# Two-layer modulated transformer trunk with gated feed-forward, pooling and latent attention

A Trainium2 kernel in Tile, and a series of changes to it. Each change is traced through the code, then its result is given.

The kernel keeps the activations in eight resident tiles `x[0]` to `x[7]`, features on partitions and 512 tokens along the row, and runs two layers of FFN, mixer and FFN. Each FP32 weight unit is loaded into a `raw` slot and split by ScalarE and VectorE (GpSimd in place of VectorE for the first six units) into F32R `hi` and `lo` tiles, and `mm3` sums three TensorE products per block in a PSUM bank. `prep` loads units in the order of the list `units`, and pools with fixed slot counts (`raw` 6, `hi` 7, `lo` 7, `act` 39, eight banks) hold the tiles. Norm and pooling steps are placed among the matmuls by `later` and `tick`, which run a hook once the estimated time in `clock` has passed. The framework tracks reads and writes of tiles and generates the semaphores that order the engines.

## The inputs

The reference program's inputs, by name, type and shape:

~~~text
x: float32 [1, 512, 1024]
c: float32 [1, 1024]
positions: int32 [1, 512]
ada_w: float32 [2, 1024, 9216]
ada_b: float32 [2, 9216]
ffn1_norm: float32 [2, 1024]
ffn1_w_gate: float32 [2, 1024, 2816]
ffn1_w_up: float32 [2, 1024, 2816]
ffn1_w_down: float32 [2, 2816, 1024]
mix_norm: float32 [2, 1024]
w_in: float32 [2, 1024, 1216]
pool_w: float32 [2, 4, 128, 128]
pool_scale: float32 [2, 512]
q_a_norm: float32 [2, 384]
w_q_b: float32 [2, 384, 768]
kv_a_norm: float32 [2, 256]
w_kv_b: float32 [2, 256, 1024]
w_out: float32 [2, 1024, 1024]
ffn2_norm: float32 [2, 1024]
ffn2_w_gate: float32 [2, 1024, 2816]
ffn2_w_up: float32 [2, 1024, 2816]
ffn2_w_down: float32 [2, 2816, 1024]
final_norm: float32 [1024]
~~~

## The kernel

This version passes the check below.

~~~python
import math
from contextlib import ExitStack
import numpy as np
import concourse.bass as bass
import concourse.tile as tile
from concourse import mybir
from concourse.masks import make_identity
from concourse._compat import with_exitstack
F32 = mybir.dt.float32
F32R = mybir.dt.float32r
BF16 = mybir.dt.bfloat16
I32 = mybir.dt.int32
AF = mybir.ActivationFunctionType
ALU = mybir.AluOpType
AX = mybir.AxisListType
P = 128
D = 1024
S = 512
L = 2
F = 2816
KD = D // P
NF = F // P
NH = 4
QL = 384
KVL = 256
EPS = 1e-6
SCALE = 1.0 / math.sqrt(192.0)
NEG = -1.0e30
V_ADAB = 0
V_N1 = 72
V_NM = 80
V_N2 = 88
V_QA = 96
V_KVA = 99
V_PS = 101
V_L = 105
V_FIN = 2 * V_L
V_INV = V_FIN + 8
NV = V_INV
PARTS = (7, 7, 8)
NW = 7
NRAW = 6
AHEAD = 4
NSW = 3
NXA = 4
MIX_UNITS = (
    [(n, 1024) for n in ("kv_in0", "kv_in1", "q_in0", "q_in1", "q_in2", "kr_in", "p_in3", "p_in2", "p_in1", "p_in0", "w_k", "w_v")]
    + [("w_pool", 512), ("w_qr", 768)]
    + [(f"wo_p{u}", 1024) for u in range(4)]
    + [("w_qn0", 768), ("w_qn1", 768)]
    + [(f"wo_a{u}", 1024) for u in range(4)]
)
MIX_OFF = {}
_o = 0
for _n, _w in MIX_UNITS:
    MIX_OFF[_n] = (_o, _w)
    _o += _w
MIX_W = _o
@with_exitstack
def trunk(ctx: ExitStack, tc: tile.TileContext, xT, c, pos, vec, cst, ada, wgu, wd, wmix, out):
    nc = tc.nc
    V, A, G, T = nc.vector, nc.scalar, nc.gpsimd, nc.tensor
    const = ctx.enter_context(tc.tile_pool(name="const", bufs=1))
    xp = ctx.enter_context(tc.tile_pool(name="xp", bufs=1))
    act = ctx.enter_context(tc.tile_pool(name="act", bufs=39))
    wp = ctx.enter_context(tc.tile_pool(name="wp", bufs=2))
    tmp = ctx.enter_context(tc.tile_pool(name="tmp", bufs=2))
    small = ctx.enter_context(tc.tile_pool(name="small", bufs=4))
    ps = ctx.enter_context(tc.tile_pool(name="ps", bufs=8, space=bass.MemoryType.PSUM))
    uid = [0]
    def nm(s):
        uid[0] += 1
        return f"{s}_{uid[0]}"
    def bank(s="b"):
        return ps.tile([P, S], F32, tag="bank", name=nm(s))
    def atile(s="a", dt=F32R):
        return act.tile([P, S], dt, tag="act", name=nm(s))
    def ttile(s="t"):
        return tmp.tile([P, S], F32, tag="tmp", name=nm(s), bufs=6)
    x = []
    for k in range(KD):
        xt = xp.tile([P, S], F32, name=f"x{k}", tag=f"x{k}")
        nc.sync.dma_start(xt, xT[k * P:(k + 1) * P, :])
        x.append(xt)
    vec_sb = const.tile([P, NV], F32, name="vec_sb")
    nc.sync.dma_start(vec_sb, vec)
    cst_sb = const.tile([P, 2], F32, name="cst_sb")
    nc.sync.dma_start(cst_sb, cst)
    c_sb = const.tile([P, D], F32, name="c_sb")
    nc.sync.dma_start(c_sb, c.to_broadcast([P, D]))
    A.activation(c_sb, c_sb, AF.Silu)
    ident = const.tile([P, P], F32, name="ident")
    make_identity(nc, ident)
    identb = const.tile([P, P], BF16, name="identb")
    V.tensor_copy(identb, ident)
    ones = const.tile([P, P], F32, name="ones")
    V.memset(ones, 1.0)
    negm = const.tile([P, P], F32, name="negm")
    V.memset(negm, 0.0)
    G.affine_select(out=negm, in_=negm, pattern=[[-1, P]], compare_op=ALU.is_ge,
                    fill=NEG, base=0, channel_multiplier=1)
    negb = const.tile([P, P], BF16, name="negb")
    V.tensor_copy(negb, negm)
    cnt_i = const.tile([P, 16], I32, name="cnt_i")
    G.iota(cnt_i, pattern=[[1, 16]], base=1, channel_multiplier=0)
    rcnt = const.tile([P, 16], F32, name="rcnt")
    V.tensor_copy(rcnt, cnt_i)
    V.reciprocal(rcnt, rcnt)
    magic = const.tile([P, 4], I32, name="magic")
    V.memset(magic, 0x5F3759DF + 1)
    sinT = const.tile([P, S], F32, name="sinT")
    cosT = const.tile([P, S], F32, name="cosT")
    def rope_tables():
        pos_i = tmp.tile([P, S], I32, name="pos_i", tag="tmp", bufs=6)
        nc.sync.dma_start(pos_i, pos.to_broadcast([P, S]))
        ang = ttile("ang")
        V.tensor_copy(ang, pos_i)
        V.tensor_scalar(ang, ang, cst_sb[:, 0:1], None, op0=ALU.mult)
        rk = ttile("rk")
        MAGIC = 12582912.0
        V.tensor_scalar(rk, ang, 1.0 / (2.0 * math.pi), MAGIC, op0=ALU.mult, op1=ALU.add)
        V.tensor_scalar(rk, rk, MAGIC, None, op0=ALU.subtract)
        C1 = 6.25
        C2 = 17.0 / 512.0
        C3 = 2.0 * math.pi - C1 - C2
        for cc in (C1, C2, C3):
            V.scalar_tensor_tensor(ang, rk, -cc, ang, op0=ALU.mult, op1=ALU.add)
        PI = 3.1415925
        V.tensor_scalar(ang, ang, PI, -PI, op0=ALU.min, op1=ALU.max)
        A.activation(sinT, ang, AF.Sin)
        V.tensor_scalar(sinT, sinT, cst_sb[:, 1:2], None, op0=ALU.mult)
        V.scalar_tensor_tensor(rk, ang, -1.0, ang, op0=ALU.mult, op1=ALU.max)
        V.tensor_scalar(rk, rk, -1.0, math.pi / 2, op0=ALU.mult, op1=ALU.add)
        A.activation(cosT, rk, AF.Sin)
    raw_mod = {}
    mods = {}
    ada_q = [(l, s, g, j) for l in range(L) for s in range(3) for g in range(12) for j in range(2)]
    def ada_block(l, s, g, j):
        if (l, s) not in raw_mod:
            raw_mod[(l, s)] = [small.tile([P, 8], F32, name=nm("rmod"), tag=f"rmod{i}", bufs=3) for i in range(3)]
        rm = raw_mod[(l, s)]
        w = wp.tile([P, D], F32, tag="raw", name=nm("ada"), bufs=NRAW)
        nc.sync.dma_start(w, ada[l, s, g, j])
        dst = rm[j][:, g:g + 1] if g < 8 else rm[2][:, 2 * (g - 8) + j:2 * (g - 8) + j + 1]
        junk = tmp.tile([P, D], BF16, name=nm("junk"), tag="junk", bufs=1)
        V.scalar_tensor_tensor(junk, w, 1.0, c_sb, op0=ALU.mult, op1=ALU.mult, accum_out=dst)
    def mod_tiles(l, s):
        if (l, s) not in mods:
            mods[(l, s)] = [small.tile([P, 8], F32, name=nm("mod"), tag=f"mod{i}", bufs=6) for i in range(3)]
        return mods[(l, s)]
    def ada_ss(l, s, ks):
        rm, (sh, am, _) = raw_mod[(l, s)], mod_tiles(l, s)
        b0 = l * V_L + V_ADAB + s * 24
        vn = l * V_L + (V_N1, V_NM, V_N2)[s]
        a, e = ks.start, ks.stop
        V.tensor_tensor(sh[:, ks], rm[0][:, ks], vec_sb[:, b0 + a:b0 + e], op=ALU.add)
        V.scalar_tensor_tensor(am[:, ks], rm[1][:, ks], 1.0, vec_sb[:, b0 + 8 + a:b0 + 8 + e], op0=ALU.add, op1=ALU.add)
        V.tensor_tensor(am[:, ks], am[:, ks], vec_sb[:, vn + a:vn + e], op=ALU.mult)
    def ada_gate(l, s):
        gt = mod_tiles(l, s)[2]
        b0 = l * V_L + V_ADAB + s * 24
        V.tensor_tensor(gt, raw_mod[(l, s)][2], vec_sb[:, b0 + 16:b0 + 24], op=ALU.add)
        if s != 1:
            V.tensor_scalar(gt, gt, 0.5, None, op0=ALU.mult)
    def ada_step(n=1, fine=False):
        for _ in range(n):
            if not ada_q:
                return
            l, s, g, j = ada_q.pop(0)
            ada_block(l, s, g, j)
            if fine and g < 8 and j == 1:
                ada_ss(l, s, slice(g, g + 1))
            elif (g, j) == (7, 1):
                ada_ss(l, s, slice(0, 8))
            if (g, j) == (11, 1):
                ada_gate(l, s)
    def ada_until(l, s, g):
        while ada_q and ada_q[0] <= (l, s, g, 1):
            ada_step()
    clock = [0.0]
    hooks = []
    def later(us, fn):
        hooks.append((clock[0] + us, len(hooks), fn))
    def tick():
        while hooks:
            h = min(hooks, key=lambda e: e[:2])
            if h[0] > clock[0]:
                return
            hooks.remove(h)
            h[2]()
    def mm(o, w, m, start, stop):
        n = m.shape[-1]
        per = 4 if w.dtype == F32 or (w.dtype == F32R and n < 256) else 1
        clock[0] += per * (n / 2400.0 + 0.0025)
        T.matmul(o, w, m, start=start, stop=stop)
    units = []
    for l in range(L):
        for s in range(3):
            if s == 1:
                for n, w in MIX_UNITS:
                    units.append((("m", l, n), wmix[l][:, MIX_OFF[n][0]:MIX_OFF[n][0] + w], w))
            else:
                f = 2 * l + (s == 2)
                c0 = 0
                for h, nf in enumerate(PARTS):
                    for cc in range(c0, c0 + nf):
                        for j in range(2):
                            units.append((("gu", f, cc, j), wgu[f, cc, j], 1024))
                    for d in range(KD):
                        units.append((("d", f, h, d), wd[f, d][:, c0 * P:(c0 + nf) * P], nf * P))
                    c0 += nf
    order = {u[0]: i for i, u in enumerate(units)}
    split = {}
    nxt = [0]
    def prep(upto, lo_eng=None):
        while nxt[0] <= min(upto, len(units) - 1):
            key, src, w = units[nxt[0]]
            raw = wp.tile([P, 1024], F32, tag="raw", name=nm("raw"), bufs=NRAW)
            nc.sync.dma_start(raw[:, :w], src)
            hi = wp.tile([P, 1024], F32R, tag="hi", name=nm("hi"), bufs=NW)
            lo = wp.tile([P, 1024], F32R, tag="lo", name=nm("lo"), bufs=NW)
            A.activation(hi[:, :w], raw[:, :w], AF.Copy)
            (lo_eng or V).tensor_tensor(lo[:, :w], raw[:, :w], hi[:, :w].bitcast(F32), op=ALU.subtract)
            split[key] = (hi, lo)
            nxt[0] += 1
    def weights(key, ahead=AHEAD):
        prep(order[key] + ahead)
        return split.pop(key)
    def mm3(blocks, before_hi=None, before_lo=None):
        n = len(blocks)
        for k, items in enumerate(blocks):
            if before_hi:
                before_hi(k)
            for o, wh, wl, ah, al in items:
                mm(o, wh, ah, k == 0, False)
            for o, wh, wl, ah, al in items:
                mm(o, wl, ah, False, False)
            tick()
        for k, items in enumerate(blocks):
            if before_lo:
                before_lo(k)
            for o, wh, wl, ah, al in items:
                mm(o, wh, al, False, k == n - 1)
            tick()
    def rsqrt(a, w):
        y = small.tile([P, 4], F32, name=nm("vy"), tag="vy")[:, :w]
        V.tensor_scalar(y.bitcast(I32), a.bitcast(I32), 1, -1, op0=ALU.logical_shift_right, op1=ALU.bitwise_xor)
        V.tensor_tensor(y.bitcast(I32), y.bitcast(I32), magic[:, :w], op=ALU.add)
        q = small.tile([P, 4], F32, name=nm("vq"), tag="vq")[:, :w]
        for _ in range(3):
            V.tensor_tensor(q, y, y, op=ALU.mult)
            V.scalar_tensor_tensor(q, q, -0.5, a, op0=ALU.mult, op1=ALU.mult)
            V.scalar_tensor_tensor(y, q, 1.5, y, op0=ALU.add, op1=ALU.mult)
        return y
    def rms_diag(acc, n, ts):
        nb = (ts.stop - ts.start) // P
        st = bank("st")
        for i in range(nb):
            mm(st[:, i * P:(i + 1) * P], acc[:, ts.start + i * P:ts.start + (i + 1) * P], ones, True, True)
        a = small.tile([P, 4], F32, name=nm("va"), tag="va")[:, :nb]
        V.tensor_scalar(a, st.rearrange("p (i j) -> p i j", j=P)[:, :nb, 0], 1.0 / n, EPS, op0=ALU.mult, op1=ALU.add)
        y = rsqrt(a, nb)
        dg = ttile("dg")[:, :nb * P]
        V.tensor_tensor(dg.rearrange("p (i j) -> p i j", j=P),
                        ident.unsqueeze(1).to_broadcast([P, nb, P]),
                        y.unsqueeze(2).to_broadcast([P, nb, P]), op=ALU.mult)
        return dg
    def rms_rows(dg):
        rb = bank("rb")[:, :dg.shape[-1]]
        mm(rb, ones, dg, True, True)
        return rb
    class Norm:
        def __init__(self, l, s):
            self.l, self.s = l, s
            self.acc = tmp.tile([P, S], F32, tag="acc", name=nm("acc"), bufs=1)
            self.hh = self.hl = None
            self.todo = {}
        def square(self, d, ts, eng):
            if d == 0:
                A.activation(self.acc[:, ts], x[0][:, ts], AF.Square)
                return
            sq = ttile("sq")
            A.activation(sq[:, ts], x[d][:, ts], AF.Square)
            eng.tensor_tensor(self.acc[:, ts], self.acc[:, ts], sq[:, ts], op=ALU.add)
        def do(self, ts, what):
            steps = self.todo[ts.start]
            if what not in steps:
                return
            while steps:
                name = next(iter(steps))
                steps.pop(name)()
                if name == what:
                    return
        def start(self, ts, delays=(1.9, 3.3, 0.3, 0.5, 4.7, 0.45)):
            d_st, d_rb, d_x, x_k, d_lo, lo_k = delays
            steps = self.todo[ts.start] = {}
            got = {}
            def st():
                got["dg"] = rms_diag(self.acc, D, ts)
                later(d_rb, lambda: self.do(ts, "rb"))
            def rb():
                got["rb"] = rms_rows(got["dg"])
                if self.hh is None:
                    self.hh = [atile("hh") for _ in range(KD)]
                    self.hl = [atile("hl") for _ in range(KD)]
                for k in range(KD):
                    later(d_x + x_k * k, lambda k=k: self.do(ts, ("hi", k)))
                for k in range(KD):
                    later(d_lo + lo_k * k, lambda k=k: self.do(ts, ("lo", k)))
            def hi(k):
                sh, am, _ = mods[(self.l, self.s)]
                if ts is ALL:
                    xa = got[k] = atile("xa", F32)
                else:
                    xa = got[k] = tmp.tile([P, 256], F32, tag="xa", name=nm("xa"), bufs=NXA)
                V.scalar_tensor_tensor(xa, x[k][:, ts], am[:, k:k + 1], got["rb"], op0=ALU.mult, op1=ALU.mult)
                A.activation(self.hh[k][:, ts], xa, AF.Identity, bias=sh[:, k:k + 1])
            def lo(k):
                sh = mods[(self.l, self.s)][0]
                V.scalar_tensor_tensor(self.hl[k][:, ts], got[k], sh[:, k:k + 1], self.hh[k][:, ts].bitcast(F32),
                                       op0=ALU.add, op1=ALU.subtract)
            steps["st"] = st
            steps["rb"] = rb
            for k in range(KD):
                steps[("hi", k)] = lambda k=k: hi(k)
                if k >= NXA - 1 and ("lo", k - NXA + 1) not in steps:
                    steps[("lo", k - NXA + 1)] = lambda k=k: lo(k - NXA + 1)
            for k in range(KD):
                if ("lo", k) not in steps:
                    steps[("lo", k)] = lambda k=k: lo(k)
            later(d_st, lambda: self.do(ts, "st"))
    def split_ps(o, ts=slice(0, S), sc=None, into=None):
        hi, lo = into if into is not None else (atile("sh"), atile("sl"))
        if sc is None:
            A.activation(hi[:, ts], o, AF.Copy)
            V.tensor_tensor(lo[:, ts], o, hi[:, ts].bitcast(F32), op=ALU.subtract)
        else:
            A.activation(hi[:, ts], o, AF.Copy, scale=sc)
            V.scalar_tensor_tensor(lo[:, ts], o, sc, hi[:, ts].bitcast(F32), op0=ALU.mult, op1=ALU.subtract)
        return hi, lo
    ALL = slice(0, S)
    HALVES = [slice(0, 256), slice(256, S)]
    def first_group(ws, nrm, token_sets):
        for ts in token_sets:
            n = ts.stop - ts.start
            os_ = [bank("fg")[:, :n] for _ in ws]
            nrm.do(ts, "rb")
            blocks = [[(o, w[0][:, k * P:(k + 1) * P], w[1][:, k * P:(k + 1) * P], nrm.hh[k][:, ts], nrm.hl[k][:, ts])
                       for o, w in zip(os_, ws)] for k in range(KD)]
            mm3(blocks, lambda k: nrm.do(ts, ("hi", k)), lambda k: nrm.do(ts, ("lo", k)))
            yield ts, os_
    def finish(nx, downs):
        for ts in HALVES:
            for d, product, add in downs:
                o = product(ts)
                add(o, ts)
                nx.square(d, ts, V)
            nx.start(ts)
    def ffn(l, s, nrm, token_sets, n_first, steps, end):
        f = 2 * l + (s == 2)
        c0 = 0
        for h, nf in enumerate(PARTS):
            hid = {}
            def evac(cc, og, ou, ts):
                if cc not in hid:
                    hid[cc] = (atile("gh"), atile("gl"))
                hi, lo = hid[cc]
                n = ts.stop - ts.start
                sg = ttile("sg")[:, :n]
                A.activation(sg, og, AF.Silu)
                V.tensor_tensor(sg, sg, ou, op=ALU.mult)
                A.activation(hi[:, ts], sg, AF.Copy)
                V.tensor_tensor(lo[:, ts], sg, hi[:, ts].bitcast(F32), op=ALU.subtract)
            done = 0
            if h == 0:
                ws = [weights(("gu", f, cc, j), 0) for cc in range(n_first) for j in range(2)]
                for ts, os_ in first_group(ws, nrm, token_sets):
                    for cc in range(n_first):
                        evac(cc, os_[2 * cc], os_[2 * cc + 1], ts)
                done = n_first
            for cc in range(c0 + done, c0 + nf):
                wg, wu = weights(("gu", f, cc, 0)), weights(("gu", f, cc, 1))
                og, ou = bank("og"), bank("ou")
                mm3([[(o, w[0][:, k * P:(k + 1) * P], w[1][:, k * P:(k + 1) * P], nrm.hh[k], nrm.hl[k])
                      for o, w in ((og, wg), (ou, wu))] for k in range(KD)])
                evac(cc, og, ou, ALL)
                ada_step(steps)
            if h == 0:
                ada_until(l, s, 11)
                if l == 0 and s == 0:
                    rope_tables()
            gt = mods[(l, s)][2]
            def product(d, w, ts):
                o = bank("od")[:, :ts.stop - ts.start]
                mm3([[(o, w[0][:, i * P:(i + 1) * P], w[1][:, i * P:(i + 1) * P],
                       hid[c0 + i][0][:, ts], hid[c0 + i][1][:, ts])] for i in range(nf)])
                return o
            def add(d, o, ts):
                V.scalar_tensor_tensor(x[d][:, ts], o, gt[:, d:d + 1], x[d][:, ts], op0=ALU.mult, op1=ALU.add)
            if h + 1 < len(PARTS):
                for d in range(KD):
                    add(d, product(d, weights(("d", f, h, d)), ALL), ALL)
                    if d % 2:
                        ada_step()
            else:
                nx = Norm(*end) if end else Final()
                for d in range(KD - NSW):
                    add(d, product(d, weights(("d", f, h, d)), ALL), ALL)
                    nx.square(d, ALL, G)
                    if d % 2:
                        ada_step()
                if end:
                    ada_until(*end, 7)
                ws = {d: weights(("d", f, h, d), 0) for d in range(KD - NSW, KD)}
                prep(order[("d", f, h, KD - 1)] + 4)
                finish(nx, [(d, lambda ts, d=d: product(d, ws[d], ts), lambda o, ts, d=d: add(d, o, ts))
                            for d in range(KD - NSW, KD)])
            c0 += nf
        return nx
    class Final(Norm):
        def __init__(self):
            super().__init__(L, 0)
        def start(self, ts):
            steps = self.todo[ts.start] = {}
            got = {}
            def st():
                got["dg"] = rms_diag(self.acc, D, ts)
                later(3.3, lambda: self.do(ts, "rb"))
            def rb():
                rbank = rms_rows(got["dg"])
                for k in range(KD):
                    o = ttile("fo")[:, ts]
                    V.scalar_tensor_tensor(o, x[k][:, ts], vec_sb[:, V_FIN + k:V_FIN + k + 1], rbank,
                                           op0=ALU.mult, op1=ALU.mult)
                    nc.sync.dma_start(out[k * P:(k + 1) * P, ts], o)
            steps["st"], steps["rb"] = st, rb
            later(1.9, lambda: self.do(ts, "st"))
    class SubNorm:
        def __init__(self, raw, n, vcol, delays=(2.5, 6.0)):
            self.raw, self.n, self.vcol = raw, n, vcol
            self.out = []
            acc = self.acc = tmp.tile([P, S], F32, tag="acc", name=nm("acs"), bufs=1)
            A.activation(acc, raw[0], AF.Square)
            for r in raw[1:]:
                sq = ttile("sq")
                A.activation(sq, r, AF.Square)
                V.tensor_tensor(acc, acc, sq, op=ALU.add)
            self.steps = [self.st, self.rb]
            self.d_rb = delays[1]
            later(delays[0], lambda: self.do(1))
        def do(self, n):
            while len(self.steps) > 2 - n:
                self.steps.pop(0)()
        def st(self):
            self.dg = rms_diag(self.acc, self.n, ALL)
            later(self.d_rb, lambda: self.do(2))
        def rb(self):
            rb = rms_rows(self.dg)
            for i, r in enumerate(self.raw):
                xr = ttile("xr")
                V.tensor_tensor(xr, r, rb, op=ALU.mult)
                hi, lo = atile("nh"), atile("nl")
                g = vec_sb[:, self.vcol + i:self.vcol + i + 1]
                A.activation(hi, xr, AF.Copy, scale=g)
                V.scalar_tensor_tensor(lo, xr, g, hi.bitcast(F32), op0=ALU.mult, op1=ALU.subtract)
                self.out.append((hi, lo))
    def rope(o):
        t1, t2 = ttile("r1"), ttile("r2")
        V.tensor_tensor(t1, o, cosT, op=ALU.mult)
        for b in (0, 64):
            V.tensor_tensor(t2[b:b + 32], o[b + 32:b + 64], sinT[b:b + 32], op=ALU.mult)
            V.tensor_tensor(t2[b + 32:b + 64], o[b:b + 32], sinT[b + 32:b + 64], op=ALU.mult)
        G.tensor_tensor(t1, t1, t2, op=ALU.add)
        return t1
    def mixer(l, nrm, end):
        vb = l * V_L
        hh, hl = nrm.hh, nrm.hl
        def proj(key):
            w = weights(("m", l, key))
            o = bank("oz")
            mm3([[(o, w[0][:, k * P:(k + 1) * P], w[1][:, k * P:(k + 1) * P], hh[k], hl[k])] for k in range(KD)])
            return o
        ws = [weights(("m", l, n), 0) for n in ("kv_in0", "kv_in1", "q_in0", "q_in1")]
        hh = None
        zs = [atile("z", F32) for _ in ws]
        for ts, os_ in first_group(ws, nrm, HALVES):
            for z, o in zip(zs, os_):
                V.tensor_copy(z[:, ts], o)
        hh, hl = nrm.hh, nrm.hl
        ckv, cq = zs[:2], zs[2:]
        kvn_ = SubNorm(ckv, KVL, vb + V_KVA)
        z = atile("z", F32)
        V.tensor_copy(z, proj("q_in2"))
        cq.append(z)
        kvn_.do(1)
        qn_ = SubNorm(cq, QL, vb + V_QA)
        kr = rope(proj("kr_in"))
        krh, krl = atile("krh"), atile("krl")
        A.activation(krh, kr, AF.Copy)
        V.tensor_tensor(krl, kr, krh.bitcast(F32), op=ALU.subtract)
        diffs = {}
        for n, g in enumerate((3, 2, 1, 0)):
            win = 2 << g
            z = atile("z", F32)
            A.activation(z, proj(f"p_in{g}"), AF.Copy)
            cur = z
            sh = 1
            while sh < win:
                nx = ttile("pw")
                G.tensor_copy(nx[:, :sh], cur[:, :sh])
                G.tensor_tensor(nx[:, sh:], cur[:, sh:], cur[:, :S - sh], op=ALU.add)
                cur = nx
                sh *= 2
            def pool_end(g=g, win=win, z=z, cur=cur):
                df = ttile("df")
                V.tensor_tensor(df[:, :win], cur[:, :win], rcnt[:, :win], op=ALU.mult)
                V.tensor_tensor(df[:, :win], df[:, :win], z[:, :win], op=ALU.subtract)
                V.scalar_tensor_tensor(df[:, win:], cur[:, win:], 1.0 / win, z[:, win:], op0=ALU.mult, op1=ALU.subtract)
                hi, lo = atile("dh"), atile("dl")
                A.activation(hi, df, AF.Copy)
                V.tensor_tensor(lo, df, hi.bitcast(F32), op=ALU.subtract)
                diffs[g] = (hi, lo)
            later(2.5 + 1.5 * (g + 1), pool_end)
        kvn_.do(2)
        qn_.do(2)
        kvn, qn = kvn_.out, qn_.out
        wk = weights(("m", l, "w_k"))
        kn = []
        for h in range(NH):
            o = bank("okn")
            mm3([[(o, wk[0][:, k * 512 + h * P:k * 512 + (h + 1) * P], wk[1][:, k * 512 + h * P:k * 512 + (h + 1) * P],
                   kvn[k][0], kvn[k][1])] for k in range(2)])
            kn.append(split_ps(o))
        wv = weights(("m", l, "w_v"))
        vv = []
        for t in range(4):
            o = bank("ov")
            tb = slice(t * P, (t + 1) * P)
            mm3([[(o, kvn[k][0][:, tb], kvn[k][1][:, tb], wv[0][:, k * 512:(k + 1) * 512], wv[1][:, k * 512:(k + 1) * 512])]
                 for k in range(2)])
            vv.append(split_ps(o))
        while len(diffs) < 4:
            h = min(hooks, key=lambda e: e[:2])
            hooks.remove(h)
            h[2]()
        w = weights(("m", l, "w_pool"))
        yp = {}
        for g in (3, 2, 1, 0):
            o = bank("op")
            cs = slice(g * P, (g + 1) * P)
            mm3([[(o, w[0][:, cs], w[1][:, cs], diffs[g][0], diffs[g][1])]])
            yp[g] = split_ps(o, sc=vec_sb[:, vb + V_PS + g:vb + V_PS + g + 1])
        w = weights(("m", l, "w_qr"))
        qr = []
        for u in range(2):
            o = bank("oqr")
            mm3([[(o, w[0][:, k * 256 + u * P:k * 256 + (u + 1) * P], w[1][:, k * 256 + u * P:k * 256 + (u + 1) * P],
                   qn[k][0], qn[k][1])] for k in range(3)])
            r = rope(o)
            a, b = atile("qra"), atile("qrb")
            A.activation(a[0:64], r[0:64], AF.Copy, scale=SCALE)
            A.activation(b[64:128], r[64:128], AF.Copy, scale=SCALE)
            V.scalar_tensor_tensor(a[64:128], r[0:64], SCALE, a[0:64].bitcast(F32), op0=ALU.mult, op1=ALU.subtract)
            V.scalar_tensor_tensor(b[0:64], r[64:128], SCALE, b[64:128].bitcast(F32), op0=ALU.mult, op1=ALU.subtract)
            qr += [a, b]
        gt = mods[(l, 1)][2]
        def product(w, d, ys, ts):
            o = bank("oo")[:, :ts.stop - ts.start]
            c = (d % 2) * P
            mm3([[(o, w[0][:, k * 256 + c:k * 256 + c + P], w[1][:, k * 256 + c:k * 256 + c + P],
                   ys[k][0][:, ts], ys[k][1][:, ts])] for k in range(4)])
            return o
        def add(d, o, ts):
            V.scalar_tensor_tensor(x[d][:, ts], o, gt[:, d:d + 1], x[d][:, ts], op0=ALU.mult, op1=ALU.add)
        def pooled(ds):
            for d in ds:
                if d % 2 == 0:
                    pooled.w = weights(("m", l, f"wo_p{d // 2}"))
                add(d, product(pooled.w, d, yp, ALL), ALL)
        pooled(range(KD - 1))
        qh = []
        def nope(h):
            if h % 2 == 0:
                nope.w = weights(("m", l, f"w_qn{h // 2}"))
            w = nope.w
            c = (h % 2) * P
            o = bank("oqn")
            mm3([[(o, w[0][:, k * 256 + c:k * 256 + c + P], w[1][:, k * 256 + c:k * 256 + c + P],
                   qn[k][0], qn[k][1])] for k in range(3)])
            qh.append(split_ps(o, sc=SCALE))
        nope(0)
        pooled([KD - 1])
        nope(1)
        jobs = [(half, h) for half in range(2) for h in range(NH)]
        probs, pts = {}, {}
        ya = [(atile("yh"), atile("yl")) for _ in range(0)]
        def scores(job):
            half, h = job
            p = wp.tile([P, 1024], F32, tag="raw", name=nm("p"), bufs=NRAW)
            sm = small.tile([P, 2], F32, name=nm("sm"), tag="sm", bufs=4)
            parts = []
            c = 0
            for i in (2 * half, 2 * half + 1):
                n = (i + 1) * P
                nn = max(n, 256)
                qs = slice(i * P, (i + 1) * P)
                o = bank("os")
                mm(o[:, :nn], qh[h][0][:, qs], kn[h][0][:, :nn], True, False)
                mm(o[:, :nn], qh[h][1][:, qs], kn[h][0][:, :nn], False, False)
                mm(o[:, :nn], qh[h][0][:, qs], kn[h][1][:, :nn], False, False)
                mm(o[:, :nn], qr[h][:, qs], krh[:, :nn], False, False)
                mm(o[:, :nn], qr[h][:, qs], krl[:, :nn], False, False)
                mm(o[:, qs], identb, negb, False, True)
                m = small.tile([P, 1], F32, name=nm("m"), tag="m", bufs=8)
                V.tensor_reduce(m, o[:, :n], axis=AX.X, op=ALU.max, negate=True)
                pp = p[:, c:c + n]
                A.activation(pp, o[:, :n], AF.Exp, bias=m, accum_out=sm[:, i % 2:i % 2 + 1])
                parts.append(pp)
                c += n
                tick()
            V.reciprocal(sm, sm)
            dg = tmp.tile([P, 2, P], F32, name=nm("sdg"), tag="xa", bufs=NXA)
            V.tensor_tensor(dg, ident.unsqueeze(1).to_broadcast([P, 2, P]),
                            sm.unsqueeze(2).to_broadcast([P, 2, P]), op=ALU.mult)
            probs[job] = parts, dg
        def transposes(job):
            half, h = job
            parts, dg = probs.pop(job)
            hi = wp.tile([P, 1024], F32R, tag="hi", name=nm("pth"), bufs=NW)
            lo = wp.tile([P, 1024], F32R, tag="lo", name=nm("ptl"), bufs=NW)
            for z in (hi, lo):
                G.memset(z[:, 0:P].bitcast(F32), 0.0)
            nj = 2 * half + 2
            last = nj - 1
            b0 = bank("t0")
            def tr(dst, i, j):
                mm(dst, parts[i][:, j * P:(j + 1) * P], dg[:, i, :], True, True)
            tr(b0[:, P:2 * P], 1, last)
            tr(b0[:, 2 * P:3 * P], 0, 0)
            tr(b0[:, 3 * P:], 1, 0)
            split_ps(b0[:, P:], slice(P, 512), into=(hi, lo))
            if half:
                b1 = bank("t1")
                for j in (1, 2):
                    for i in range(2):
                        tr(b1[:, ((j - 1) * 2 + i) * P:((j - 1) * 2 + i + 1) * P], i, j)
                split_ps(b1, slice(512, 1024), into=(hi, lo))
            tick()
            pts[job] = (hi, lo)
        def values(job):
            half, h = job
            hi, lo = pts.pop(job)
            if half == 0:
                ya.append((atile("yh"), atile("yl")))
            o = bank("opv")[:, :256]
            cs = slice(h * P, (h + 1) * P)
            nj = 2 * half + 2
            for n, j in enumerate([*range(nj)]):
                c = 0 if j == nj - 1 else 256 * (j + 1)
                vh, vl = vv[j][0][:, cs], vv[j][1][:, cs]
                mm(o, vh, hi[:, c:c + 256], n == 0, False)
                mm(o, vl, hi[:, c:c + 256], False, False)
                mm(o, vh, lo[:, c:c + 256], False, n == nj - 1)
            tick()
            split_ps(o, HALVES[half], into=ya[h])
        nx = Norm(*end)
        woa = {}
        def out_a(ds, ts):
            for d in ds:
                if d // 2 not in woa:
                    woa[d // 2] = weights(("m", l, f"wo_a{d // 2}"), 0)
                add(d, product(woa[d // 2], d, ya, ts), ts)
                nx.square(d, ts, V)
        n = len(jobs)
        fill = {7: [0, 1, 2], 8: [3, 4], 9: [5]}
        for i in range(n + 3):
            if i < n:
                scores(jobs[i])
            if i in (0, 1):
                nope(2 + i)
            if i in fill:
                out_a(fill[i], HALVES[0])
            if 0 <= i - 2 < n:
                transposes(jobs[i - 2])
            if 0 <= i - 3 < n:
                values(jobs[i - 3])
        out_a([6, 7], HALVES[0])
        nx.start(HALVES[0])
        out_a(range(KD), HALVES[1])
        nx.start(HALVES[1])
        prep(order[("m", l, "wo_a3")] + 3)
        return nx
    nrm = Norm(0, 0)
    for d in range(KD):
        nrm.square(d, ALL, G)
    nrm.start(ALL)
    prep(1, G)
    for k in range(KD):
        ada_step(2, fine=True)
        if k in (1, 3):
            prep(k + 2, G)
    nrm.do(ALL, "rb")
    for l in range(L):
        nrm = ffn(l, 0, nrm, [ALL] if l == 0 else HALVES, 3 if l == 0 else 2, 2, (l, 1))
        ada_until(l, 1, 11)
        nrm = mixer(l, nrm, (l, 2))
        nrm = ffn(l, 2, nrm, HALVES, 2, 1, (l + 1, 0) if l + 1 < L else None)
    while hooks:
        h = min(hooks, key=lambda e: e[:2])
        hooks.remove(h)
        h[2]()
def _inv_freq():
    return (1.0 / (np.float32(10000.0) ** (np.arange(0, 64, 2, dtype=np.float32) / np.float32(64)))).astype(np.float32)
def _cols(v):
    return v.reshape(-1, P).T
def kernel(**inputs):
    import concourse.bacc as bacc
    from concourse.bass_utils import run_bass_kernel_spmd
    a = {k: np.asarray(v) for k, v in inputs.items()}
    cc = np.ascontiguousarray
    xT = cc(a["x"][0].T)
    aw = a["ada_w"].reshape(L, D, 3, 3, 8, P)
    ss = aw[:, :, :, 0:2].transpose(0, 2, 4, 3, 5, 1)
    gg = aw[:, :, :, 2].reshape(L, D, 3, 4, 2, P).transpose(0, 2, 3, 4, 5, 1)
    ada = cc(np.concatenate([ss, gg], axis=2))
    vcols = []
    for l in range(L):
        vcols += [_cols(a["ada_b"][l]), _cols(a["ffn1_norm"][l]), _cols(a["mix_norm"][l]), _cols(a["ffn2_norm"][l]),
                  _cols(a["q_a_norm"][l]), _cols(a["kv_a_norm"][l]), _cols(a["pool_scale"][l])]
    vcols.append(_cols(a["final_norm"]))
    vec = cc(np.concatenate(vcols, axis=1))
    p = np.arange(P)
    cst = cc(np.stack([_inv_freq()[p % 32], np.where(p % 64 < 32, -1.0, 1.0).astype(np.float32)], axis=1))
    wgu, wd = [], []
    for l in range(L):
        for n in ("ffn1", "ffn2"):
            g = a[f"{n}_w_gate"][l].reshape(KD, P, NF, P)
            u = a[f"{n}_w_up"][l].reshape(KD, P, NF, P)
            wgu.append(np.stack([g, u]).transpose(3, 0, 2, 1, 4).reshape(NF, 2, P, 1024))
            d = a[f"{n}_w_down"][l].reshape(NF, P, KD, P)
            wd.append(d.transpose(2, 1, 0, 3).reshape(KD, P, NF * P))
    wgu, wd = cc(np.stack(wgu)), cc(np.stack(wd))
    wmix = []
    for l in range(L):
        wi = a["w_in"][l].reshape(KD, P, -1)
        def blk(cols):
            return wi[:, :, cols].transpose(1, 0, 2).reshape(P, KD * P)
        b = {}
        r = np.arange
        for j in range(2):
            b[f"kv_in{j}"] = blk(896 + j * P + r(P))
        for j in range(3):
            b[f"q_in{j}"] = blk(512 + j * P + r(P))
        b["kr_in"] = blk(1152 + r(P) % 64)
        for j in range(4):
            b[f"p_in{j}"] = blk(j * P + r(P))
        wk = a["w_kv_b"][l].reshape(2, P, NH, 2, P).transpose(3, 1, 0, 2, 4).reshape(2, P, 1024)
        b["w_k"], b["w_v"] = wk[0], wk[1]
        wq = a["w_q_b"][l].reshape(3, P, NH, 192).transpose(1, 0, 2, 3)
        b["w_qn0"] = wq[:, :, 0:2, :128].reshape(P, 768)
        b["w_qn1"] = wq[:, :, 2:4, :128].reshape(P, 768)
        b["w_qr"] = wq[..., 128:].reshape(P, 768)
        b["w_pool"] = a["pool_w"][l].transpose(1, 0, 2).reshape(P, 512)
        wo = a["w_out"][l].reshape(2, 4, P, 4, 256).transpose(0, 3, 2, 1, 4).reshape(2, 4, P, 1024)
        for u in range(4):
            b[f"wo_p{u}"], b[f"wo_a{u}"] = wo[0, u], wo[1, u]
        wmix.append(np.concatenate([b[n] for n, _ in MIX_UNITS], axis=1))
    wmix = cc(np.stack(wmix))
    arrays = {"xT": xT, "c": cc(a["c"]), "pos": cc(a["positions"]), "vec": vec, "cst": cst, "ada": ada,
              "wgu": wgu, "wd": wd, "wmix": wmix}
    nc = bacc.Bacc("TRN2", target_bir_lowering=False, num_devices=1)
    args = [nc.dram_tensor(f"in_{n}", v.shape, mybir.dt.from_np(v.dtype), kind="ExternalInput").ap()
            for n, v in arrays.items()]
    out = nc.dram_tensor("out_0", (D, S), F32, kind="ExternalOutput").ap()
    with tile.TileContext(nc) as tc:
        trunk(tc, *args, out)
    r = run_bass_kernel_spmd(nc, [{f"in_{n}": v for n, v in arrays.items()}], core_ids=[0])
    return np.ascontiguousarray(r.results[0]["out_0"].T).reshape(1, S, D)
~~~

## The check

Each version is built for the chip and then run in the instruction-level simulator with its race detector on. The run must end, and the outputs must be finite and agree with the reference within bounds. A version can fail by a data race (a PSUM bank conflict among them), a semaphore race, a deadlock, NaN or inf, wrong values, a read of memory that it has not written, or a refusal by the build. The simulator fills memory that was never written with NaN and refuses most reads of bytes that still belong to an earlier tile. Tile gives a tile its slot at its first write; tiles of one tag take their slots in the order in which the code first writes them, while other ready work may be reordered; a deadlock over slots is found when the kernel is built.

## Change 1, to the kernel above

~~~diff
--- before.py
+++ after.py
@@ -44,7 +44,7 @@
 NSW = 3
 NXA = 4
 MIX_UNITS = (
-    [(n, 1024) for n in ("kv_in0", "kv_in1", "q_in0", "q_in1", "q_in2", "kr_in", "p_in3", "p_in2", "p_in1", "p_in0", "w_k", "w_v")]
+    [(n, 1024) for n in ("kv_in0", "kv_in1", "q_in0", "q_in1", "q_in2", "kr_in", "p_in0", "p_in1", "p_in2", "p_in3", "w_k", "w_v")]
     + [("w_pool", 512), ("w_qr", 768)]
     + [(f"wo_p{u}", 1024) for u in range(4)]
     + [("w_qn0", 768), ("w_qn1", 768)]
@@ -498,8 +498,8 @@
         krh, krl = atile("krh"), atile("krl")
         A.activation(krh, kr, AF.Copy)
         V.tensor_tensor(krl, kr, krh.bitcast(F32), op=ALU.subtract)
-        diffs = {}
-        for n, g in enumerate((3, 2, 1, 0)):
+        diffs = []
+        for g in range(4):
             win = 2 << g
             z = atile("z", F32)
             A.activation(z, proj(f"p_in{g}"), AF.Copy)
@@ -519,8 +519,8 @@
                 hi, lo = atile("dh"), atile("dl")
                 A.activation(hi, df, AF.Copy)
                 V.tensor_tensor(lo, df, hi.bitcast(F32), op=ALU.subtract)
-                diffs[g] = (hi, lo)
-            later(2.5 + 1.5 * (g + 1), pool_end)
+                diffs.append((hi, lo))
+            later(2.0 + 2.0 * (g + 1), pool_end)
         kvn_.do(2)
         qn_.do(2)
         kvn, qn = kvn_.out, qn_.out
@@ -544,12 +544,12 @@
             hooks.remove(h)
             h[2]()
         w = weights(("m", l, "w_pool"))
-        yp = {}
-        for g in (3, 2, 1, 0):
+        yp = []
+        for g in range(4):
             o = bank("op")
             cs = slice(g * P, (g + 1) * P)
             mm3([[(o, w[0][:, cs], w[1][:, cs], diffs[g][0], diffs[g][1])]])
-            yp[g] = split_ps(o, sc=vec_sb[:, vb + V_PS + g:vb + V_PS + g + 1])
+            yp.append(split_ps(o, sc=vec_sb[:, vb + V_PS + g:vb + V_PS + g + 1]))
         w = weights(("m", l, "w_qr"))
         qr = []
         for u in range(2):
@@ -619,13 +619,12 @@
                 c += n
                 tick()
             V.reciprocal(sm, sm)
-            dg = tmp.tile([P, 2, P], F32, name=nm("sdg"), tag="xa", bufs=NXA)
-            V.tensor_tensor(dg, ident.unsqueeze(1).to_broadcast([P, 2, P]),
-                            sm.unsqueeze(2).to_broadcast([P, 2, P]), op=ALU.mult)
-            probs[job] = parts, dg
+            for i in range(2):
+                G.tensor_scalar(parts[i], parts[i], sm[:, i:i + 1], None, op0=ALU.mult)
+            probs[job] = parts
         def transposes(job):
             half, h = job
-            parts, dg = probs.pop(job)
+            parts = probs.pop(job)
             hi = wp.tile([P, 1024], F32R, tag="hi", name=nm("pth"), bufs=NW)
             lo = wp.tile([P, 1024], F32R, tag="lo", name=nm("ptl"), bufs=NW)
             for z in (hi, lo):
@@ -634,7 +633,8 @@
             last = nj - 1
             b0 = bank("t0")
             def tr(dst, i, j):
-                mm(dst, parts[i][:, j * P:(j + 1) * P], dg[:, i, :], True, True)
+                clock[0] += 0.22
+                T.transpose(dst, parts[i][:, j * P:(j + 1) * P], ident)
             tr(b0[:, P:2 * P], 1, last)
             tr(b0[:, 2 * P:3 * P], 0, 0)
             tr(b0[:, 3 * P:], 1, 0)
@@ -672,20 +672,22 @@
                 add(d, product(woa[d // 2], d, ya, ts), ts)
                 nx.square(d, ts, V)
         n = len(jobs)
-        fill = {7: [0, 1, 2], 8: [3, 4], 9: [5]}
-        for i in range(n + 3):
+        for i in range(n + 2):
             if i < n:
                 scores(jobs[i])
             if i in (0, 1):
                 nope(2 + i)
-            if i in fill:
-                out_a(fill[i], HALVES[0])
+            if i == 6:
+                out_a([0, 1, 2], HALVES[0])
+            if i == 7:
+                out_a([3, 4, 5], HALVES[0])
+            if 0 <= i - 1 < n:
+                transposes(jobs[i - 1])
+            if i == 8:
+                out_a([6, 7], HALVES[0])
+                nx.start(HALVES[0])
             if 0 <= i - 2 < n:
-                transposes(jobs[i - 2])
-            if 0 <= i - 3 < n:
-                values(jobs[i - 3])
-        out_a([6, 7], HALVES[0])
-        nx.start(HALVES[0])
+                values(jobs[i - 2])
         out_a(range(KD), HALVES[1])
         nx.start(HALVES[1])
         prep(order[("m", l, "wo_a3")] + 3)
~~~

This change takes the pool groups in ascending order into lists, scales `parts` by `sm` on GpSimd before plain transposes, and shortens the attention pipeline by one iteration. Two things are to be checked: whether the `pool_end` hooks append to `diffs` in the order of `g`, and whether all four heads of `ya` hold their first half before `out_a([0, 1, 2], HALVES[0])` at `i == 6`.

`later` stores `clock[0] + us`, and the four delays are 4, 6, 8 and 10 µs for `g` from 0 to 3. `clock` only rises, by at least one `proj` between two calls, so the four deadlines strictly ascend. `tick` and the loop `while len(diffs) < 4` both take the smallest entry. The appends come in the order of `g`, and all four are in the list before `diffs[g]` is read.

`jobs[0]` to `jobs[3]` are the four heads of half 0. `values(jobs[i - 2])` runs them at `i` = 2 to 5, each appending a pair to `ya` and writing columns 0 to 255. `out_a([0, 1, 2], HALVES[0])` at `i == 6` reads only those columns. Half 1 is written at `i` = 6 to 9, before `out_a(range(KD), HALVES[1])`.

`G.tensor_scalar` reads `sm` after `V.reciprocal` and rewrites `parts[i]` in SBUF, which `T.transpose` then reads, so `hi` and `lo` receive normalised rows. Four `wo_a` units and two transposed jobs hold six of seven `hi` slots. The call `nx.start(HALVES[0])` at `i == 8` follows all eight squares of that half in `acc`, and no `dg` takes an `xa` slot now.

Verdict: it passes the check.

Result: the version passed the check.

## Change 2, to the kernel above

~~~diff
--- before.py
+++ after.py
@@ -44,10 +44,10 @@
 NSW = 3
 NXA = 4
 MIX_UNITS = (
-    [(n, 1024) for n in ("kv_in0", "kv_in1", "q_in0", "q_in1", "q_in2", "kr_in", "p_in3", "p_in2", "p_in1", "p_in0", "w_k", "w_v")]
-    + [("w_pool", 512), ("w_qr", 768)]
+    [(n, 1024) for n in ("kv_in0", "kv_in1", "q_in0", "q_in1", "q_in2", "kr_in", "p_in0", "p_in1", "p_in2", "p_in3", "w_k", "w_v")]
+    + [("w_pool", 512)]
     + [(f"wo_p{u}", 1024) for u in range(4)]
-    + [("w_qn0", 768), ("w_qn1", 768)]
+    + [("w_qr", 768), ("w_qn0", 768), ("w_qn1", 768)]
     + [(f"wo_a{u}", 1024) for u in range(4)]
 )
 MIX_OFF = {}
~~~

This change reorders `MIX_UNITS`, listing the `p_in` units upwards and `w_qr` after the `wo_p` units, and leaves the mixer's order of use alone. Two things are to be checked: whether the host's `wmix` columns and the `MIX_OFF` slices still agree for every name, and whether the `hi` and `lo` slots that `prep` takes ahead of use can always be freed by work that does not wait on them.

`MIX_OFF` accumulates widths while walking `MIX_UNITS`, the host builds `wmix` from `[b[n] for n, _ in MIX_UNITS]`, and `units` slices by `MIX_OFF[n]`. All three walk the same list and each name keeps its width, so every slice holds its own weight.

Number the units from `kv_in0` = 0: `p_in0` to `p_in3` are 6 to 9, `w_pool` 12, `wo_p` 13 to 16, `w_qr` 17, `w_qn` 18 and 19, `wo_a` 20 to 23. `proj("p_in3")` preps to 13; units 6 to 12 hold all seven slots and 13 waits. The product reads unit 9, already split, and frees its slot for 13.

`weights(("m", l, "w_qr"))` preps to 21. Units 13 to 19 hold seven, so 20 and 21 wait, with two of six `raw` slots. The `w_qr` matmuls read 17 and `qn` and free a slot for 20; `pooled` reads 13 and `yp` and frees one for 21. Neither reads 20 or 21, so no circle forms. At `nope(0)` units 16 and 18 to 22 hold six.

Verdict: it passes the check.

Result: the version passed the check.

## Change 3, to the kernel above

~~~diff
--- before.py
+++ after.py
@@ -436,7 +436,7 @@
             steps["st"], steps["rb"] = st, rb
             later(1.9, lambda: self.do(ts, "st"))
     class SubNorm:
-        def __init__(self, raw, n, vcol, delays=(2.5, 6.0)):
+        def __init__(self, raw, n, vcol, delays=(2.5, 3.7, 0.5)):
             self.raw, self.n, self.vcol = raw, n, vcol
             self.out = []
             acc = self.acc = tmp.tile([P, S], F32, tag="acc", name=nm("acs"), bufs=1)
~~~

This change gives `SubNorm` a three-element default for `delays`, with 3.7 in place of 6.0 between `st` and `rb`. Two things are to be checked: whether every element of `delays` that `SubNorm` reads has the meaning its code expects, and whether `rb`, placed earlier, still follows `st` and takes its `tmp` and `act` slots without waiting on later work.

`SubNorm` reads `delays` twice: `later(delays[0], lambda: self.do(1))` takes 2.5 and `self.d_rb = delays[1]` takes 3.7. Both are waits in µs, as the code expects, and the third element is not read.

`do` pops `self.steps` from the front, so `st` runs before `rb`, and `st` itself registers the hook for `rb`. A `proj` is 24 matmuls of 0.216 µs, 5.2 µs. For `kvn_`, `st` falls inside the `q_in2` product and `rb`, after the four FP32 matmuls of `st`, about 7.2 µs after construction, inside that of `kr_in`. For `qn_`, `rb` falls inside the product of `p_in3`.

`rb` reads `self.dg`, `ones`, `vec_sb` and the `raw` tiles, all written earlier in the code. For `kvn_`, `dg`, two `sq` and two `xr` need five of six `tmp` slots; for `qn_`, `dg`, the two `rope` tiles and three `xr` need six. In `act`, 16 `hh`/`hl`, four `kvn`, two `kr`, three `z` and six new tiles make 31 of 39. Every slot is available without later work.

Verdict: it passes the check.

Result: the version passed the check.

## Change 4, on top of change 1

~~~diff
--- before.py
+++ after.py
@@ -45,9 +45,9 @@
 NXA = 4
 MIX_UNITS = (
     [(n, 1024) for n in ("kv_in0", "kv_in1", "q_in0", "q_in1", "q_in2", "kr_in", "p_in0", "p_in1", "p_in2", "p_in3", "w_k", "w_v")]
-    + [("w_pool", 512), ("w_qr", 768)]
+    + [("w_pool", 512)]
     + [(f"wo_p{u}", 1024) for u in range(4)]
-    + [("w_qn0", 768), ("w_qn1", 768)]
+    + [("w_qr", 768), ("w_qn0", 768), ("w_qn1", 768)]
     + [(f"wo_a{u}", 1024) for u in range(4)]
 )
 MIX_OFF = {}
@@ -436,7 +436,7 @@
             steps["st"], steps["rb"] = st, rb
             later(1.9, lambda: self.do(ts, "st"))
     class SubNorm:
-        def __init__(self, raw, n, vcol, delays=(2.5, 6.0)):
+        def __init__(self, raw, n, vcol, delays=(2.5, 3.7, 0.5)):
             self.raw, self.n, self.vcol = raw, n, vcol
             self.out = []
             acc = self.acc = tmp.tile([P, S], F32, tag="acc", name=nm("acs"), bufs=1)
@@ -492,7 +492,7 @@
         z = atile("z", F32)
         V.tensor_copy(z, proj("q_in2"))
         cq.append(z)
-        kvn_.do(1)
+        kvn_.do(2)
         qn_ = SubNorm(cq, QL, vb + V_QA)
         kr = rope(proj("kr_in"))
         krh, krl = atile("krh"), atile("krl")
@@ -550,19 +550,6 @@
             cs = slice(g * P, (g + 1) * P)
             mm3([[(o, w[0][:, cs], w[1][:, cs], diffs[g][0], diffs[g][1])]])
             yp.append(split_ps(o, sc=vec_sb[:, vb + V_PS + g:vb + V_PS + g + 1]))
-        w = weights(("m", l, "w_qr"))
-        qr = []
-        for u in range(2):
-            o = bank("oqr")
-            mm3([[(o, w[0][:, k * 256 + u * P:k * 256 + (u + 1) * P], w[1][:, k * 256 + u * P:k * 256 + (u + 1) * P],
-                   qn[k][0], qn[k][1])] for k in range(3)])
-            r = rope(o)
-            a, b = atile("qra"), atile("qrb")
-            A.activation(a[0:64], r[0:64], AF.Copy, scale=SCALE)
-            A.activation(b[64:128], r[64:128], AF.Copy, scale=SCALE)
-            V.scalar_tensor_tensor(a[64:128], r[0:64], SCALE, a[0:64].bitcast(F32), op0=ALU.mult, op1=ALU.subtract)
-            V.scalar_tensor_tensor(b[0:64], r[64:128], SCALE, b[64:128].bitcast(F32), op0=ALU.mult, op1=ALU.subtract)
-            qr += [a, b]
         gt = mods[(l, 1)][2]
         def product(w, d, ys, ts):
             o = bank("oo")[:, :ts.stop - ts.start]
@@ -577,7 +564,20 @@
                 if d % 2 == 0:
                     pooled.w = weights(("m", l, f"wo_p{d // 2}"))
                 add(d, product(pooled.w, d, yp, ALL), ALL)
-        pooled(range(KD - 1))
+        pooled(range(KD))
+        w = weights(("m", l, "w_qr"))
+        qr = []
+        for u in range(2):
+            o = bank("oqr")
+            mm3([[(o, w[0][:, k * 256 + u * P:k * 256 + (u + 1) * P], w[1][:, k * 256 + u * P:k * 256 + (u + 1) * P],
+                   qn[k][0], qn[k][1])] for k in range(3)])
+            r = rope(o)
+            a, b = atile("qra"), atile("qrb")
+            A.activation(a[0:64], r[0:64], AF.Copy, scale=SCALE)
+            A.activation(b[64:128], r[64:128], AF.Copy, scale=SCALE)
+            V.scalar_tensor_tensor(a[64:128], r[0:64], SCALE, a[0:64].bitcast(F32), op0=ALU.mult, op1=ALU.subtract)
+            V.scalar_tensor_tensor(b[0:64], r[64:128], SCALE, b[64:128].bitcast(F32), op0=ALU.mult, op1=ALU.subtract)
+            qr += [a, b]
         qh = []
         def nope(h):
             if h % 2 == 0:
@@ -619,12 +619,13 @@
                 c += n
                 tick()
             V.reciprocal(sm, sm)
-            for i in range(2):
-                G.tensor_scalar(parts[i], parts[i], sm[:, i:i + 1], None, op0=ALU.mult)
-            probs[job] = parts
+            dg = tmp.tile([P, 2, P], F32, name=nm("sdg"), tag="xa", bufs=NXA)
+            V.tensor_tensor(dg, ident.unsqueeze(1).to_broadcast([P, 2, P]),
+                            sm.unsqueeze(2).to_broadcast([P, 2, P]), op=ALU.mult)
+            probs[job] = parts, dg
         def transposes(job):
             half, h = job
-            parts = probs.pop(job)
+            parts, dg = probs.pop(job)
             hi = wp.tile([P, 1024], F32R, tag="hi", name=nm("pth"), bufs=NW)
             lo = wp.tile([P, 1024], F32R, tag="lo", name=nm("ptl"), bufs=NW)
             for z in (hi, lo):
~~~

This change moves the `w_qr` block and its units behind `pooled(range(KD))`, finishes `kvn_` earlier, shortens a `SubNorm` delay, and builds `dg` in `scores` in place of scaling `parts`. Two things are to be checked: whether each `x[d]` receives its pooled product exactly once, and whether the factor `1/sm` held in `dg` reaches the `hi` and `lo` that `transposes` writes.

`pooled(range(KD))` now covers `d` = 0 to 7, and for each calls `add(d, product(pooled.w, d, yp, ALL), ALL)`, which accumulates into `x[d]` in place. After `nope(0)` the line `pooled([KD - 1])` still stands. There `d` is 7, which is odd, so `pooled.w` is not reloaded and still names the `wo_p3` tiles; `yp` is unchanged too. The same product, times the same `gt[:, 7:8]`, is added to `x[7]` a second time. Features 896 to 1023 of all 512 tokens carry the pooled branch twice, in both layers, and every later norm of `x` reads them.

`scores` puts `1/sm` on the diagonals of `dg` and leaves `parts` as bare exponentials. `transposes` unpacks `dg`, but `tr` is that of the version it starts from, `T.transpose(dst, parts[i][:, j * P:(j + 1) * P], ident)`. So `hi` and `lo` receive unnormalised rows, a second fault. The repeated add is met first, since it stands before `scores(jobs[0])`; both leave wrong sums in `x`.

Verdict: it gives wrong values.

Result: the version gave wrong values.

~~~text
output 0 (1, 512, 1024): relative error 3.679e-01 (under 2e-2 is asked for); farthest at (0, 422, 1008): -8.886225700378418 for -4.698400974273682
~~~

## Change 5, on top of change 1

~~~diff
--- before.py
+++ after.py
@@ -45,9 +45,9 @@
 NXA = 4
 MIX_UNITS = (
     [(n, 1024) for n in ("kv_in0", "kv_in1", "q_in0", "q_in1", "q_in2", "kr_in", "p_in0", "p_in1", "p_in2", "p_in3", "w_k", "w_v")]
-    + [("w_pool", 512), ("w_qr", 768)]
+    + [("w_pool", 512)]
     + [(f"wo_p{u}", 1024) for u in range(4)]
-    + [("w_qn0", 768), ("w_qn1", 768)]
+    + [("w_qr", 768), ("w_qn0", 768), ("w_qn1", 768)]
     + [(f"wo_a{u}", 1024) for u in range(4)]
 )
 MIX_OFF = {}
@@ -436,7 +436,7 @@
             steps["st"], steps["rb"] = st, rb
             later(1.9, lambda: self.do(ts, "st"))
     class SubNorm:
-        def __init__(self, raw, n, vcol, delays=(2.5, 6.0)):
+        def __init__(self, raw, n, vcol, delays=(2.5, 3.7, 0.5)):
             self.raw, self.n, self.vcol = raw, n, vcol
             self.out = []
             acc = self.acc = tmp.tile([P, S], F32, tag="acc", name=nm("acs"), bufs=1)
@@ -492,7 +492,7 @@
         z = atile("z", F32)
         V.tensor_copy(z, proj("q_in2"))
         cq.append(z)
-        kvn_.do(1)
+        kvn_.do(2)
         qn_ = SubNorm(cq, QL, vb + V_QA)
         kr = rope(proj("kr_in"))
         krh, krl = atile("krh"), atile("krl")
@@ -550,19 +550,6 @@
             cs = slice(g * P, (g + 1) * P)
             mm3([[(o, w[0][:, cs], w[1][:, cs], diffs[g][0], diffs[g][1])]])
             yp.append(split_ps(o, sc=vec_sb[:, vb + V_PS + g:vb + V_PS + g + 1]))
-        w = weights(("m", l, "w_qr"))
-        qr = []
-        for u in range(2):
-            o = bank("oqr")
-            mm3([[(o, w[0][:, k * 256 + u * P:k * 256 + (u + 1) * P], w[1][:, k * 256 + u * P:k * 256 + (u + 1) * P],
-                   qn[k][0], qn[k][1])] for k in range(3)])
-            r = rope(o)
-            a, b = atile("qra"), atile("qrb")
-            A.activation(a[0:64], r[0:64], AF.Copy, scale=SCALE)
-            A.activation(b[64:128], r[64:128], AF.Copy, scale=SCALE)
-            V.scalar_tensor_tensor(a[64:128], r[0:64], SCALE, a[0:64].bitcast(F32), op0=ALU.mult, op1=ALU.subtract)
-            V.scalar_tensor_tensor(b[0:64], r[64:128], SCALE, b[64:128].bitcast(F32), op0=ALU.mult, op1=ALU.subtract)
-            qr += [a, b]
         gt = mods[(l, 1)][2]
         def product(w, d, ys, ts):
             o = bank("oo")[:, :ts.stop - ts.start]
@@ -577,7 +564,20 @@
                 if d % 2 == 0:
                     pooled.w = weights(("m", l, f"wo_p{d // 2}"))
                 add(d, product(pooled.w, d, yp, ALL), ALL)
-        pooled(range(KD - 1))
+        pooled(range(KD))
+        w = weights(("m", l, "w_qr"))
+        qr = []
+        for u in range(2):
+            o = bank("oqr")
+            mm3([[(o, w[0][:, k * 256 + u * P:k * 256 + (u + 1) * P], w[1][:, k * 256 + u * P:k * 256 + (u + 1) * P],
+                   qn[k][0], qn[k][1])] for k in range(3)])
+            r = rope(o)
+            a, b = atile("qra"), atile("qrb")
+            A.activation(a[0:64], r[0:64], AF.Copy, scale=SCALE)
+            A.activation(b[64:128], r[64:128], AF.Copy, scale=SCALE)
+            V.scalar_tensor_tensor(a[64:128], r[0:64], SCALE, a[0:64].bitcast(F32), op0=ALU.mult, op1=ALU.subtract)
+            V.scalar_tensor_tensor(b[0:64], r[64:128], SCALE, b[64:128].bitcast(F32), op0=ALU.mult, op1=ALU.subtract)
+            qr += [a, b]
         qh = []
         def nope(h):
             if h % 2 == 0:
@@ -589,7 +589,6 @@
                    qn[k][0], qn[k][1])] for k in range(3)])
             qh.append(split_ps(o, sc=SCALE))
         nope(0)
-        pooled([KD - 1])
         nope(1)
         jobs = [(half, h) for half in range(2) for h in range(NH)]
         probs, pts = {}, {}
@@ -672,22 +671,20 @@
                 add(d, product(woa[d // 2], d, ya, ts), ts)
                 nx.square(d, ts, V)
         n = len(jobs)
-        for i in range(n + 2):
+        fill = {7: [0, 1, 2], 8: [3, 4], 9: [5]}
+        for i in range(n + 3):
             if i < n:
                 scores(jobs[i])
             if i in (0, 1):
                 nope(2 + i)
-            if i == 6:
-                out_a([0, 1, 2], HALVES[0])
-            if i == 7:
-                out_a([3, 4, 5], HALVES[0])
-            if 0 <= i - 1 < n:
-                transposes(jobs[i - 1])
-            if i == 8:
-                out_a([6, 7], HALVES[0])
-                nx.start(HALVES[0])
+            if i in fill:
+                out_a(fill[i], HALVES[0])
             if 0 <= i - 2 < n:
-                values(jobs[i - 2])
+                transposes(jobs[i - 2])
+            if 0 <= i - 3 < n:
+                values(jobs[i - 3])
+        out_a([6, 7], HALVES[0])
+        nx.start(HALVES[0])
         out_a(range(KD), HALVES[1])
         nx.start(HALVES[1])
         prep(order[("m", l, "wo_a3")] + 3)
~~~

This change moves the `w_qr` block and its units behind `pooled(range(KD))`, drops `pooled([KD - 1])`, finishes `kvn_` earlier, shortens a `SubNorm` delay, and restores the longer attention loop with `fill`. Two things are to be checked: whether the `raw`, `hi` and `lo` slots suffice with `transposes` and `values` one iteration later, and whether each `x[d]` receives its pooled product exactly once.

`scores` takes a `raw` slot for `p` and `transposes(jobs[i - 2])` is its last reader, so jobs `i`, `i - 1` and `i - 2` hold three of six. `nope(2)` at `i` = 0 preps up to the layer's last mixer unit, `wo_a3`, so `out_a` later finds all its weights split. In `hi`, and likewise in `lo`, four `wo_a` units stay to the end. `transposes(jobs[i - 2])` stands before `values(jobs[i - 3])`, which adds two jobs: six of seven. `nope(3)` reads `w_qn1` at `i` = 1, before the first `transposes` at `i` = 2. Ahead of the loop, units are used in list order with at most four ahead, so at most five are held.

`pooled(range(KD))` visits each `d` from 0 to 7 once, loading `wo_p0` to `wo_p3` at even `d`, and the call after `nope(0)` is deleted. Each `x[d]` gets one pooled product.

`values(jobs[3])` runs at `i` = 6 and `fill` first reads `ya` at `i` = 7, so four heads are ready. `kvn_.do(2)` pops any remaining `st` and then `rb`, whose inputs are written.

Verdict: it passes the check.

Result: the version passed the check.

## Change 6, to the kernel above

~~~diff
--- before.py
+++ after.py
@@ -672,20 +672,22 @@
                 add(d, product(woa[d // 2], d, ya, ts), ts)
                 nx.square(d, ts, V)
         n = len(jobs)
-        fill = {7: [0, 1, 2], 8: [3, 4], 9: [5]}
-        for i in range(n + 3):
+        for i in range(n + 2):
             if i < n:
                 scores(jobs[i])
             if i in (0, 1):
                 nope(2 + i)
-            if i in fill:
-                out_a(fill[i], HALVES[0])
+            if i == 6:
+                out_a([0, 1, 2], HALVES[0])
+            if i == 7:
+                out_a([3, 4, 5], HALVES[0])
+            if 0 <= i - 1 < n:
+                transposes(jobs[i - 1])
+            if i == 8:
+                out_a([6, 7], HALVES[0])
+                nx.start(HALVES[0])
             if 0 <= i - 2 < n:
-                transposes(jobs[i - 2])
-            if 0 <= i - 3 < n:
-                values(jobs[i - 3])
-        out_a([6, 7], HALVES[0])
-        nx.start(HALVES[0])
+                values(jobs[i - 2])
         out_a(range(KD), HALVES[1])
         nx.start(HALVES[1])
         prep(order[("m", l, "wo_a3")] + 3)
~~~

This change runs `transposes` and `values` one iteration sooner, moves the `out_a` calls for the first half, and calls `nx.start(HALVES[0])` inside the loop. Two things are to be checked: whether all four heads of `ya` hold their first half before `out_a` reads them at `i == 6`, and whether the hooks started at `i == 8` find `acc` complete and their `xa` and `act` slots freeable.

`jobs[0]` to `jobs[3]` are heads 0 to 3 of half 0, and `values(jobs[i - 2])` runs them at `i` = 2 to 5. Each appends a pair to `ya` and its `split_ps` fills columns 0 to 255. `out_a([0, 1, 2], HALVES[0])` at `i == 6` reads those columns of four finished pairs; `values(jobs[4])` in the same iteration writes columns 256 to 511.

The calls at `i` = 6, 7 and 8 square `d` = 0 to 2, 3 to 5 and 6 to 7 into `acc[:, 0:256]`, so all eight squares stand before `nx.start(HALVES[0])`. Later squares for `HALVES[1]` write other columns.

`transposes(jobs[7])`, the last reader of a `dg`, precedes `nx.start`, so all four `xa` slots can be freed. In `steps`, `("lo", 0)` stands before `("hi", 4)`, and so on, so at most four `xa` tiles are held at once. The first `hi` step comes 5.5 µs or more after the start, while the two remaining `values` calls take 2.6 µs. `ya`, `vv` and 16 `hh`/`hl` tiles need at most 32 of 39 `act` slots.

Verdict: it passes the check.

Result: the version passed the check.
